# A change to a kernel

A Trainium2 kernel in raw Bass. Each change is traced through the code before it is run; then its result is given, and at the end why.

## The inputs

From the reference program:

~~~python
D_MODEL = 1024
BATCH = 1
SEQ = 1024
DEPTH = 1
DEC_BATCH = 8
DEC_SEQ = 1
PAST_LEN = 8192
PAGE_SIZE = 128
CONV_DIM = D_MODEL // 2
CONV_GROUPS = 8
CONV_WIDTH = 3
N_HEADS = 8
V_HEAD_DIM = (D_MODEL - CONV_DIM) // N_HEADS
QK_NOPE_DIM = 64
QK_ROPE_DIM = 32
Q_RANK = 384
KV_RANK = 256
MIX_DIM = CONV_DIM + N_HEADS * V_HEAD_DIM
IN_DIM = 3 * CONV_DIM + Q_RANK + KV_RANK + QK_ROPE_DIM
D_FF = -(-8 * D_MODEL // 768) * 256
ROPE_THETA = 10000.0
Q_BLOCK = 128
LN_EPS = 1e-5
RMS_EPS = 1e-6
ALPHA = (2 * DEPTH) ** 0.25
BETA = (8 * DEPTH) ** -0.25
SM_SCALE = (QK_NOPE_DIM + QK_ROPE_DIM) ** -0.5
NEG_INF = -1e30
kernel_name = 'hymba_conv_mla_deepnorm_adaln_step'
_drawn_inputs = setup_inputs
def setup_inputs(seed: int = 0) -> dict:
    key = jax.random.key(seed)
    ks = jax.random.split(key, 26)
    f32 = jnp.float32
    n_pages = PAST_LEN // PAGE_SIZE
    n_phys = (5 * DEC_BATCH * n_pages) // 4
    def nrm(k, shape, s):
        return jax.random.normal(k, shape, f32) * s
    page_table = jax.random.permutation(ks[5], n_phys)[:DEC_BATCH * n_pages].reshape(DEC_BATCH, n_pages).astype(jnp.int32)
    return {
        'x_prompt': nrm(ks[0], (BATCH, SEQ, D_MODEL), 1.0),
        'x_sample': nrm(ks[1], (DEC_BATCH, DEC_SEQ, D_MODEL), 1.0),
        'cache_latent': nrm(ks[2], (DEPTH, n_phys, PAGE_SIZE, KV_RANK), 1.0),
        'cache_k_rope': nrm(ks[3], (DEPTH, n_phys, PAGE_SIZE, QK_ROPE_DIM), 1.0),
        'state_conv': nrm(ks[4], (DEPTH, DEC_BATCH, CONV_WIDTH - 1, CONV_DIM), 1.0),
        'page_table': page_table,
        'c_prompt': nrm(ks[6], (BATCH, D_MODEL), 1.0),
        'c_sample': nrm(ks[7], (DEC_BATCH, D_MODEL), 1.0),
        'w_ada': nrm(ks[8], (DEPTH, D_MODEL, 6 * D_MODEL), 0.1 * D_MODEL ** -0.5),
        'b_ada': nrm(ks[9], (DEPTH, 6 * D_MODEL), 0.01),
        'w_in': nrm(ks[10], (DEPTH, D_MODEL, IN_DIM), D_MODEL ** -0.5),
        'conv_w': nrm(ks[11], (DEPTH, CONV_WIDTH, CONV_DIM), CONV_WIDTH ** -0.5),
        'g_q': 1.0 + nrm(ks[12], (DEPTH, Q_RANK), 0.02),
        'g_kv': 1.0 + nrm(ks[13], (DEPTH, KV_RANK), 0.02),
        'w_uq': nrm(ks[14], (DEPTH, Q_RANK, N_HEADS, QK_NOPE_DIM + QK_ROPE_DIM), Q_RANK ** -0.5),
        'w_uk': nrm(ks[15], (DEPTH, KV_RANK, N_HEADS, QK_NOPE_DIM), KV_RANK ** -0.5),
        'w_uv': nrm(ks[16], (DEPTH, KV_RANK, N_HEADS, V_HEAD_DIM), KV_RANK ** -0.5),
        'w_o': nrm(ks[17], (DEPTH, MIX_DIM, D_MODEL), BETA * MIX_DIM ** -0.5),
        'ln1_g': 1.0 + nrm(ks[18], (DEPTH, D_MODEL), 0.02),
        'ln1_b': nrm(ks[19], (DEPTH, D_MODEL), 0.01),
        'w_gate': nrm(ks[20], (DEPTH, D_MODEL, D_FF), D_MODEL ** -0.5),
        'w_up': nrm(ks[21], (DEPTH, D_MODEL, D_FF), D_MODEL ** -0.5),
        'w_down': nrm(ks[22], (DEPTH, D_FF, D_MODEL), BETA * D_FF ** -0.5),
        'ln2_g': 1.0 + nrm(ks[23], (DEPTH, D_MODEL), 0.02),
        'ln2_b': nrm(ks[24], (DEPTH, D_MODEL), 0.01),
    }
def setup_inputs(seed=0):
    import zlib
    import numpy as np
    out = dict(_drawn_inputs(seed))
    spreads = {}
    factors = {'cache_latent': 8.0,
     'cache_k_rope': 8.0,
     'g_q': 8.0,
     'g_kv': 2.703,
     'ln1_g': 2.79,
     'ln1_b': 5.432,
     'ln2_g': 2.904,
     'ln2_b': 5.696}
    for name, (base, spread) in spreads.items():
        noise = np.random.default_rng([zlib.crc32(name.encode()), seed]).standard_normal(out[name].shape)
        drawn = base * np.exp(spread * noise) if base else spread * noise
        out[name] = __import__('jax').numpy.asarray(drawn.astype(out[name].dtype))
    for name, factor in factors.items():
        out[name] = (out[name] * factor).astype(out[name].dtype)
    return out
~~~

## The kernel

This version passes the check below. Parts that the changes do not touch are left out, as marked.

~~~python
from contextlib import ExitStack
import concourse.bass as bass
from concourse import mybir
F32 = mybir.dt.float32
F32R = mybir.dt.float32r
I32 = mybir.dt.int32
U32 = mybir.dt.uint32
ALU = mybir.AluOpType
ACT = mybir.ActivationFunctionType
AX_X = mybir.AxisListType.X
P = 128
D = 1024
KD = D // P
SEQ = 1024
NS = 8
# ... lines 16 to 18 left out
H = 8
NOPE, ROPE, HD, VD = 64, 32, 96, 64
QR, KVR = 384, 256
KQ, KV = QR // P, KVR // P
FF = 2816
PAGE = 128
PAST = 8192
NPG = PAST // PAGE
NAT = QR + KVR + ROPE
# ... lines 28 to 32 left out
class Order:
    def __init__(self, eng, sem, base=0):
        self.eng, self.sem, self.base, self.n = eng, sem, base, 0
    def mark(self, ins):
        self.n += 1
        ins.then_inc(self.sem, 1)
        return self
    def wait(self):
        self.eng.wait_ge(self.sem, self.base + self.n)
    def then(self, ins):
        self.mark(ins).wait()
def wait(eng, sem, value):
    if not isinstance(value, int) or value > 0:
        eng.wait_ge(sem, value)
# ... lines 47 to 50 left out
        self.ps = ctx.enter_context(nc.psum_tensor("ps", [P, 8, 512], F32))
# ... lines 52 to 65 left out
TOK = 16
NGR = NS * PAST // (P * TOK)
GPS = NGR // NS
PARTS = 4
OW = KVR + 2
RING = 6
FIRST, LATER = 4, 8
LOADS = [("chunk", n) for n in range(FIRST)]
for _g in range(NGR):
# ... lines 75 to 78 left out
def phase_sample(core, io, S):
    nc = core.nc
    with ExitStack() as scope:
# ... lines 82 to 84 left out
        ps, ident, modT = core.ps, core.ident, core.modT
        ring = sb("ring", [P, RING, TOK * KVR])
        kraw = sb("kr_raw", [P, RING, TOK, ROPE])
        turned_rows = sb("rows_T", [P, 2 * TOK * (KVR + ROPE)])
        n0, n1, n2 = KD * NAT, KD * NAT + KQ * H * HD, KD * NAT + KQ * H * HD + KV * H * NOPE
        w_nat = turned_rows[:, 0:n0].rearrange("p (k n) -> p k n", n=NAT)
        w_uq = turned_rows[:, n0:n1].rearrange("p (k n) -> p k n", n=H * HD)
        w_uk = turned_rows[:, n1:n2].rearrange("p (k n) -> p k n", n=H * NOPE)
        n3 = 2 * TOK * KVR
        latT = turned_rows[:, 0:n3].rearrange("p (a i b n) -> p a i b n", a=2, i=TOK, b=8)
        krT = turned_rows[:, n3:].rearrange("p (a i n) -> p a i n", a=2, i=TOK)
# ... lines 96 to 116 left out
        wukT = o_flat[0:NOPE, 0:H * KV * P].rearrange("p (h k r) -> p h k r", h=H, k=KV)
        sq = sb("sq_s", [NS, QR])
        stat = sb("stat_s", [NS, 6])
        cqn = sb("cqn_s", [NS, QR])
        cqT = sb("cqT_s", [P, KQ, NS])
        new_latT = sb("latT_s", [P, KV, NS])
        q = sb("q_s", [NS, H, HD])
        qr_in = sb("qr_in", [NS, H, ROPE])
        kr_in = sb("kr_in", [NS, ROPE])
        t1 = sb("t1_s", [NS, H, 16])
        t2 = sb("t2_s", [NS, H, 16])
        qT = sb("qT_s", [HD, H, NS])
        q_lat = sb("q_lat", [P, P])
        q_pick = sb("q_pick", [P, 4, P])
        p_sb = sb("p_sb", [P, 4, 4, 32])
        pT = sb("p_T", [P, 2, 4, 4, 32])
        m4 = sb("m4", [P, 2, GPS])
        e4 = sb("e4", [P, 2, GPS])
        o_row = sb("o_row", [P, 2, OW])
        lat_s, kr_s, s_new, q32, zk, idx = S["lat_s"], S["kr_s"], S["s_new"], S["q32"], S["zk"], S["idx"]
        TILES_AT, PTURN, PO, SUM, MOD = range(4), 4, 5, 6, 7
        c_in, b_in, x_in, wn_in, wq_in, small_in = (sem(n) for n in (
            "c_in", "b_in", "x_in", "w_nat_in", "w_uq_in", "small_in"))
        wk_in = sem("w_uk_in")
        ada_in = [sem(f"ada_in{j}") for j in range(FIRST)]
        lat_in = [sem(f"lat_in{j}") for j in range(RING)]
        kraw_in = [sem(f"kraw_in{j}") for j in range(RING)]
        row_out, ada_turned, padded, gather_set = sem("row_out"), sem("ada_turned"), sem("padded"), sem("gather_set")
        ada_sum, mod_out, ident_ok, idx_ok = sem("ada_sum"), sem("mod_out"), S["ident_ok"], sem("idx_ok")
        act1, pe1, dve1, out1 = sem("act1"), sem("pe1"), sem("dve1"), sem("out1")
        dve1_order, kn_read = sem("dve1_order"), sem("kn_read")
        turned, scored, s_out, summed, weighed, pT_clear = (sem(n) for n in (
            "rows_turned", "scored", "s_out", "s_summed", "weighed", "pT_clear"))
        mx_out, exp_out, p_turned, pT_out = (sem(n) for n in ("mx_out", "exp_out", "p_turned", "pT_out"))
        o_out, top_out, e_out, merging, merged = (sem(n) for n in ("o_out", "top_out", "e_out", "merging", "merged"))
        o_free = [sem("o_free0"), sem("o_free1")]
        merged_last, last_order = sem("merged_last"), sem("last_order")
        w_in_nat = io["w_in"][0].rearrange("(k p) n -> p k n", p=P)[:, :, 3 * CONV:]
        w_ada = io["w_ada"][0].rearrange("(k p) n -> p k n", p=P)
        lat_rows_d = io["cache_latent"].rearrange("l n (g i) d -> (l n g) (i d)", i=TOK)
        kr_rows_d = io["cache_k_rope"].rearrange("l n (g i) d -> (l n g) (i d)", i=TOK)
# ... lines 158 to 166 stand in the diff
        def buffer(kind, n):
            return ring[:, PLACE[kind, n] % RING]
        def chunk(n):
            return buffer("chunk", n).rearrange("p (k c) -> p k c", c=512)
        def rows_of(g):
            return buffer("group", g).rearrange("p (i d) -> p i d", d=KVR)
        def wait_free(eng, kind, n):
            u = PLACE[kind, n]
            if u >= RING:
                used, m = LOADS[u - RING]
                eng.wait_ge(ada_sum if used == "chunk" else weighed, m + 1)
        def chunk_at(t):
            n = FIRST + (t - 5) // 3
            return n if t >= 5 and t % 3 == 2 and n < FIRST + LATER else None
        def mod_row(n):
            return 1 + n % 2 if n < FIRST else MOD
        with nc.Block() as block:
            @block.sync
            def _(sp):
                sp.dma_start(crow[0:NS, :], io["c_sample"]).then_inc(c_in, 16)
                sp.dma_start(crow[NS:NS + 1, :], io["c_prompt"]).then_inc(c_in, 16)
                sp.dma_start(brow[:], io["b_ada"].rearrange("l (m p) -> (l m) p", p=P)).then_inc(b_in, 16)
                def store(s):
                    if s == NS - 1:
                        sp.wait_ge(merged_last, 1)
                    else:
                        sp.wait_ge(merged, s + 1)
                    stored_at = S["last_stored"] if s == NS - 1 else o_free[s % 2]
                    for j in range(PARTS):
                        sp.dma_start(io["o_scratch"][s, j], row_of(s)[32 * j:32 * j + H, :]).then_inc(stored_at, 16)
                stored = 0
                for n in range(FIRST + LATER):
                    while n >= FIRST and 3 * (n - FIRST) + 1 > GPS * stored + 9:
                        store(stored)
                        stored += 1
                    if n == FIRST:
                        sp.wait_ge(dve1, V["kr"])
                        sp.dma_start(io["new_latent_sample"].rearrange("l b s r -> (l b s) r"), lat_s[:]).then_inc(out1, 16)
                        sp.dma_start(io["new_k_rope_sample"].rearrange("l b s r -> (l b s) r"), kr_s[:]).then_inc(out1, 16)
                    wait_free(sp, "chunk", n)
# ... lines 207 to 213 left out
            def _(pool):
# ... lines 215 to 237 left out
                for g in range(NGR):
                    wait_free(pool, "group", g)
                    if g >= RING:
                        pool.wait_ge(weighed, g - RING + 1)
                    ap = idx[:, g:g + 1].bitcast(U32)
                    pool.indirect_dma_start(buffer("group", g), None, lat_rows_d,
                                            bass.IndirectOffsetOnAxis(ap=ap, axis=0),
                                            bounds_check=n_rows - 1).then_inc(lat_in[g % RING], 16)
                    pool.indirect_dma_start(kraw[:, g % RING].rearrange("p i d -> p (i d)"), None, kr_rows_d,
                                            bass.IndirectOffsetOnAxis(ap=ap, axis=0),
                                            bounds_check=n_rows - 1).then_inc(kraw_in[g % RING], 16)
# ... lines 249 to 252 left out
            def _(act):
                act.dma_start(xs[:], io["x_sample"].rearrange("b s d -> (b s) d")).then_inc(x_in, 16)
                act.dma_start(w_uk, io["w_uk"][0].rearrange("(k p) h d -> p k (h d)", p=P)).then_inc(wk_in, 16)
# ... lines 256 to 268 left out
                act.wait_ge(pe1, E["proj_part"])
                act.activation(nat_part[:, 0:QR], ps[:, 3, 0:QR], ACT.Copy)
                act.activation(nat_part[:, QR:], ps[:, 4, 0:NAT - QR], ACT.Copy).then_inc(act1, 1)
                act.wait_ge(pe1, E["proj"])
# ... lines 273 to 275 left out
                act.wait_ge(dve1, V["mean"])
                act.activation(stat[:, 4:6], stat[:, 2:4], ACT.Sqrt).then_inc(act1, 1)
                for t in range(SLOTS):
                    g = t - 3
                    if 0 <= g < NGR:
# ... lines 281 to 285 left out
                    if 0 <= g < NGR:
# ... lines 287 to 300 left out
                    for half in range(2):
                        g = t - 1
                        if 0 <= g < NGR:
                            act.wait_ge(scored, g + 1)
# ... lines 305 to 307 left out
                        if half == 0 and 0 <= g < NGR:
# ... lines 309 to 316 left out
            def _(pe):
# ... lines 318 to 321 left out
                last.then_inc(pe1, 1)
# ... lines 323 to 327 left out
                last.then_inc(pe1, 1)
                pe.wait_ge(wk_in, 16)
                for b in range(4):
                    for j in range(4):
                        h, k = 2 * b + j // 2, j % 2
                        last = pe.transpose(ps[0:NOPE, 4 + b, j * P:(j + 1) * P], w_uk[:, k, h * NOPE:(h + 1) * NOPE], ident[:])
                    last.then_inc(pe1, 1)
                pe.wait_ge(dve1, V["cT"])
# ... lines 336 to 346 left out
                    last.then_inc(ada_sum, 1)
                def turn_mod(n):
                    bank = 0 if n < FIRST else MOD
                    pe.wait_ge(row_out, n + 1)
                    wait(pe, mod_out, n)
                    if n == 0:
                        pe.wait_ge(gather_set, 1)
                    for m in range(4):
                        last = pe.matmul(ps[:, bank, m * 9:m * 9 + 9], mod_part[:, n % 2, m * P:(m + 1) * P], gather4[:],
                                         start=True, stop=True)
                    last.then_inc(ada_turned, 1)
                for n in range(FIRST):
                    modulate(n)
                    if n:
                        turn_mod(n - 1)
                turn_mod(FIRST - 1)
                pe.wait_ge(wn_in, 16)
                pe.wait_ge(dve1, V["uT"])
                for k in range(KD):
                    at = 32 * (k % 4)
                    pe.matmul(ps[at:at + 32, 3, 0:QR], uT[:, k, :], w_nat[:, k, 0:QR], start=k < 4, stop=k >= 4)
                for k in range(KD):
                    at = 32 * (k % 4)
                    last = pe.matmul(ps[at:at + 32, 4, 0:NAT - QR], uT[:, k, :], w_nat[:, k, QR:], start=k < 4, stop=k >= 4)
                last.then_inc(pe1, 1)
                pe.wait_ge(act1, A["nat_part"])
                pe.matmul(ps[0:NS, 3, 0:QR], gather4[:, 0:NS], nat_part[:, 0:QR], start=True, stop=True)
                pe.matmul(ps[0:NS, 4, 0:NAT - QR], gather4[:, 0:NS], nat_part[:, QR:], start=True, stop=True).then_inc(pe1, 1)
                pe.wait_ge(dve1, V["cqn"])
                for k in range(KQ):
                    last = pe.transpose(ps[:, 5, k * NS:(k + 1) * NS], cqn[:, k * P:(k + 1) * P], ident[0:NS, 0:NS])
                last.then_inc(pe1, 1)
                pe.wait_ge(dve1, V["kr"])
                for k in range(KV):
                    last = pe.transpose(ps[:, 4, k * NS:(k + 1) * NS], lat_s[:, k * P:(k + 1) * P], ident[0:NS, 0:NS])
                last.then_inc(pe1, 1)
                pe.wait_ge(wq_in, 16)
                pe.wait_ge(dve1, V["cqT"])
                for k in range(KQ):
                    for b in range(2):
# ... lines 387 to 392 stand in the diff
                last.then_inc(pe1, 1)
                pe.wait_ge(dve1, V["qT"])
                for k in range(KV):
                    for h in range(H):
                        last = pe.matmul(ps[:, 6, (k * H + h) * NS:(k * H + h + 1) * NS], wukT[:, h, k, :],
                                         qT[0:NOPE, h, :], start=True, stop=True)
                last.then_inc(pe1, 1)
                pe.wait_ge(dve1, V["q_lat"])
# ... lines 401 to 413 stand in the diff
                            for c in range(4):
                                b = 4 * half + c
                                pe.matmul(ps[32 * c:32 * c + 32, a, :], q32[rows, s, b, :], latT[rows, g % 2, :, b, :],
                                          start=half == 0, stop=False)
                    for a in TILES_AT:
                        rows = slice(32 * a, 32 * a + 32)
                        k_rope = krT[rows, g % 2].rearrange("p i n -> p (i n)")
                        for c in range(4):
                            at = slice(c * P, (c + 1) * P)
                            last = pe.matmul(ps[32 * c:32 * c + 32, a, at], zk[rows, s, :], k_rope[:, at], start=False, stop=True)
                    last.then_inc(scored, 1)
                def add_up(g):
                    wait(pe, exp_out, g)
                    for a in TILES_AT:
                        if a % 2 == 0:
                            pe.wait_ge(s_out, 2 * g + a // 2 + 1)
                        for c in range(4):
                            last = pe.matmul(ps[32 * c:32 * c + 32, SUM, a * P:(a + 1) * P], minus[:],
                                             s_sb[:, a, c * P:(c + 1) * P], start=a == 0, stop=a == 3)
                    last.then_inc(summed, 1)
                def turn_p(g):
                    pe.wait_ge(exp_out, g + 1)
                    wait(pe, pT_out, g)
                    for i in range(4):
                        last = pe.transpose(ps[:, PTURN, i * P:(i + 1) * P], p_sb[:, i].rearrange("p a n -> p (a n)"), ident[:])
                    last.then_inc(p_turned, 1)
                def weigh(g):
                    pe.wait_ge(pT_out, g + 1)
                    wait(pe, o_out, g)
                    for i in range(4):
                        for c in range(4):
                            last = pe.matmul(ps[32 * c:32 * c + 32, PO, 0:KVR], pT[:, g % 2, i, c, :],
                                             rows_of(g)[:, 4 * c + i, :], start=i == 0, stop=i == 3)
                    last.then_inc(weighed, 1)
                for t in range(NGR + 3):
                    if 0 <= t - 3:
                        weigh(t - 3)
                    if chunk_at(t) is not None:
                        modulate(chunk_at(t))
                    if 0 <= t - 2 < NGR:
                        add_up(t - 2)
                    if 0 <= t - 1 < NGR:
# ... lines 456 to 458 left out
                    if 0 <= t - 2 < NGR:
                        turn_p(t - 2)
            @block.vector
            def _(dve):
                order = Order(dve, dve1_order)
                for z in (q32, zk):
                    order.mark(dve.memset(z[:], 0.0))
# ... lines 466 to 469 left out
                order.mark(dve.tensor_scalar(S["row"][:], S["row"][:], PAGE // TOK - 1, None, ALU.bitwise_and))
                order.then(dve.tensor_scalar(S["idx"][:], S["pt"][:], PAGE // TOK, None, ALU.mult))
                dve.tensor_tensor(S["idx"][:], S["idx"][:], S["row"][:].to_broadcast([P, NGR]), ALU.add).then_inc(idx_ok, 1)
                dve.wait_ge(ident_ok, 2)
                order.mark(dve.tensor_tensor(gather4[:], ident[:, 0:9], ident[:, 32:41], ALU.add))
                order.then(dve.tensor_tensor(gather_half[:], ident[:, 64:73], ident[:, 96:105], ALU.add))
                dve.tensor_tensor(gather4[:], gather4[:], gather_half[:], ALU.add).then_inc(gather_set, 1)
                dve.wait_ge(pe1, E["bxT"])
                order.mark(dve.tensor_copy(bT[:], ps[:, 3, 128:176]))
                dve.tensor_copy(xT[:].rearrange("p k s -> p (k s)"), ps[:, 3, 256:320]).then_inc(dve1, 1)
                dve.wait_ge(padded, 2)
                dve.tensor_copy(cT[:, :, 0:NS + 1], ps[:, 0, 0:72].rearrange("p (k s) -> p k s", s=9)).then_inc(dve1, 1)
                for b in range(4):
                    dve.wait_ge(pe1, E["wukT0"] + b)
                    last = dve.tensor_copy(wukT[:, 2 * b:2 * b + 2].rearrange("p h k r -> p (h k r)"), ps[0:NOPE, 4 + b, :])
                last.then_inc(dve1, 1)
                order.mark(dve.tensor_copy(q_pick[:].rearrange("p b (a d) -> p b a d", a=4),
                                           ident[:].rearrange("p (b d) -> p b d", b=4).unsqueeze(2).to_broadcast([P, 4, 4, 32])))
                order.mark(dve.tensor_tensor(minus[:], ident[:, 0:32], ident[:, 32:64], ALU.add))
                order.then(dve.tensor_tensor(minus_half[:], ident[:, 64:96], ident[:, 96:128], ALU.add))
                order.then(dve.scalar_tensor_tensor(minus[:], minus[:], -1.0, minus_half[:], ALU.mult, ALU.subtract))
                dve.memset(pT[:], 0.0).then_inc(pT_clear, 1)
                for b in range(2):
                    dve.memset(o_row[:, b], 0.0).then_inc(o_free[b], 64)
                def mod(n):
                    dve.wait_ge(ada_turned, n + 1)
                    bank = 0 if n < FIRST else MOD
                    dve.tensor_tensor(modT[:, n * 4:n * 4 + 4, :], ps[:, bank, 0:36].rearrange("p (m c) -> p m c", c=9),
                                      bT[:, n * 4:n * 4 + 4].unsqueeze(2).to_broadcast([P, 4, 9]), ALU.add).then_inc(mod_out, 1)
                for n in range(FIRST):
                    mod(n)
                dve.wait_ge(mod_out, FIRST)
                order.then(dve.tensor_scalar(modT[:, KD:2 * KD], modT[:, KD:2 * KD], 1.0, None, ALU.add))
                dve.wait_ge(dve1, V["bxT"])
                order.then(dve.tensor_tensor(xT[:], xT[:], modT[:, KD:2 * KD, 0:NS], ALU.mult))
                dve.tensor_tensor(uT[:, :, 0:NS], xT[:], modT[:, 0:KD, 0:NS], ALU.add).then_inc(dve1, 1)
                dve.wait_ge(act1, A["sq_kv"])
                dve.wait_ge(small_in, 48)
                order.mark(dve.tensor_scalar(stat[:, 2:3], stat[:, 0:1], 1.0 / QR, RMS_EPS, ALU.mult, ALU.add))
                dve.tensor_scalar(stat[:, 3:4], stat[:, 1:2], 1.0 / KVR, RMS_EPS, ALU.mult, ALU.add).then_inc(dve1, 1)
                dve.wait_ge(act1, A["root"])
                order.then(dve.reciprocal(stat[:, 4:6], stat[:, 4:6]))
                dve.scalar_tensor_tensor(cqn[:], ps[0:NS, 3, 0:QR], stat[:, 4:5], g_q[:], ALU.mult, ALU.mult).then_inc(dve1, 1)
                dve.scalar_tensor_tensor(lat_s[:], ps[0:NS, 4, 0:KVR], stat[:, 5:6], g_kv[:], ALU.mult, ALU.mult).then_inc(dve1, 1)
                order.then(dve.tensor_copy(kr_in[:], ps[0:NS, 4, KVR:KVR + ROPE]))
                cos, sin = cs[:, 0:16], cs[:, 16:32]
                order.mark(dve.tensor_tensor(t1[:, 0], kr_in[:, 0:16], cos, ALU.mult))
                order.mark(dve.tensor_tensor(t1[:, 1], kr_in[:, 16:32], cos, ALU.mult))
                order.mark(dve.tensor_tensor(t2[:, 0], kr_in[:, 16:32], sin, ALU.mult))
                order.then(dve.tensor_tensor(t2[:, 1], kr_in[:, 0:16], sin, ALU.mult))
                order.mark(dve.tensor_tensor(kr_s[:, 0:16], t1[:, 0], t2[:, 0], ALU.subtract))
                dve.tensor_tensor(kr_s[:, 16:32], t1[:, 1], t2[:, 1], ALU.add).then_inc(dve1, 1)
                dve.wait_ge(dve1, V["kr"])
                order.wait()
                dve.wait_ge(pe1, E["cqT"])
# ... lines 525 to 530 stand in the diff
                    order.mark(dve.tensor_scalar(qr_in[:, 4 * b:4 * b + 4], src[:, :, NOPE:], SM, None, ALU.mult))
                    order.mark(dve.tensor_scalar(q[:, 4 * b:4 * b + 4, 0:NOPE], src[:, :, 0:NOPE], SM, None, ALU.mult))
                order.wait()
                cosb, sinb = (x.unsqueeze(1).to_broadcast([NS, H, 16]) for x in (cos, sin))
                order.mark(dve.tensor_tensor(t1[:], qr_in[:, :, 0:16], cosb, ALU.mult))
                order.then(dve.tensor_tensor(t2[:], qr_in[:, :, 16:32], sinb, ALU.mult))
                order.then(dve.tensor_tensor(q[:, :, NOPE:NOPE + 16], t1[:], t2[:], ALU.subtract))
                order.mark(dve.tensor_tensor(t1[:], qr_in[:, :, 16:32], cosb, ALU.mult))
                order.then(dve.tensor_tensor(t2[:], qr_in[:, :, 0:16], sinb, ALU.mult))
                dve.tensor_tensor(q[:, :, NOPE + 16:], t1[:], t2[:], ALU.add).then_inc(dve1, 1)
                dve.wait_ge(dve1, V["q"])
                dve.wait_ge(pe1, E["qT"])
                dve.tensor_copy(qT[:].rearrange("p h s -> p (h s)"), ps[0:HD, 5, 0:H * NS]).then_inc(dve1, 1)
# ... lines 544 to 565 stand in the diff
                    if 0 <= g < NGR:
                        dve.wait_ge(summed, g + 1)
# ... lines 568 to 579 stand in the diff
                        order.mark(dve.tensor_copy(kn[:, :, 0:NOPE], ps[0:NS, MOD, :].rearrange("p (h d) -> p h d", d=NOPE)))
                        order.then(dve.tensor_copy(kn[:, :, NOPE:], kr_s[:].unsqueeze(1).to_broadcast([NS, H, ROPE])))
                        order.then(dve.tensor_tensor(prod, q[:], kn, ALU.mult))
                        dve.tensor_reduce(s_new[:], prod, AX_X, ALU.add).then_inc(kn_read, 1)
                    if t % GPS == 2 and t > GPS:
                        s = t // GPS - 1
                        dve.wait_ge(o_free[s % 2], 64 * (s // 2 + 1))
                        dve.wait_ge(mx_out, GPS * (s + 1))
                        dve.tensor_reduce(o_row[:, s % 2, KVR + 1:], m4[:, s % 2], AX_X, ALU.min).then_inc(top_out, 1)
                dve.wait_ge(mod_out, FIRST + LATER)
                order.mark(dve.tensor_scalar(modT[:, 2 * KD:3 * KD], modT[:, 2 * KD:3 * KD], 1.0, None, ALU.add))
                order.then(dve.tensor_scalar(modT[:, 4 * KD:], modT[:, 4 * KD:], 1.0, None, ALU.add))
                final, parts = row_of(NS - 1)[:, 0:KVR + 1], o_all[:, (NS - 1) % 2]
                step = Order(dve, last_order)
                dve.wait_ge(e_out, NS)
                dve.wait_ge(o_out, NGR)
                step.then(dve.tensor_scalar(final, parts[:, 0], e4[:, (NS - 1) % 2, 0:1], None, ALU.mult))
                for f in range(1, GPS):
                    last = dve.scalar_tensor_tensor(final, parts[:, f], e4[:, (NS - 1) % 2, f:f + 1], final, ALU.mult, ALU.add)
                    if f < GPS - 1:
                        step.then(last)
                last.then_inc(merged_last, 1)
class DecodeJoin:
    def __init__(self, core, scope, S):
        self.core, self.lat_s, self.s_new, self.last_stored = core, S["lat_s"], S["s_new"], S["last_stored"]
        self.rows_in, self.top_out, self.e_out, self.normed, self.turned, self.oT_out, self.valued, self.done = (
            core.lasting_sem("join_" + n) for n in ("rows_in", "top", "e", "normed", "turned", "oT", "valued", "done"))
        self.order = core.lasting_sem("join_order")
        self.fetches = NS + 2 * H
    def make_room(self, over, w_uv):
        self.w_uv = w_uv
        self.rows, self.lat_rows, self.s_rows, self.m_all, self.m_top, self.e_all, self.fin, self.den, self.oT = over(
            ("o_rows", [NS * H, PARTS, OW], F32), ("lat_rows", [NS * H, KVR], F32), ("s_rows", [NS * H, 1], F32),
            ("m_all", [NS * H, PARTS + 1], F32), ("m_top", [NS * H, 1], F32), ("e_all", [NS * H, PARTS + 1], F32),
            ("o_fin", [NS * H, KVR + 1], F32), ("den", [NS * H, 1], F32), ("oT_s", [P, KV, NS, H], F32))
    def fetch(self, eng, io):
        eng.wait_ge(self.last_stored, 64)
        for s in range(NS):
            eng.dma_start(self.rows[s * H:(s + 1) * H], io["o_scratch"][s].rearrange("f h w -> h f w")).then_inc(self.rows_in, 16)
        for h in range(H):
            eng.dma_start(self.lat_rows[h::H, :], self.lat_s[:]).then_inc(self.rows_in, 16)
            eng.dma_start(self.s_rows[h::H, :], self.s_new[:, h:h + 1]).then_inc(self.rows_in, 16)
    def weigh(self, dve):
        order = Order(dve, self.order)
        m_all, m_top, e_all, fin = self.m_all, self.m_top, self.e_all, self.fin
        dve.wait_ge(self.rows_in, 16 * self.fetches)
        order.mark(dve.tensor_scalar(m_all[:, 0:PARTS], self.rows[:, :, KVR + 1], -1.0, None, ALU.mult))
# ... lines 627 to 630 left out
        order.mark(dve.tensor_scalar(fin[:, 0:KVR], self.lat_rows[:], e_all[:, PARTS:], None, ALU.mult))
# ... lines 632 to 639 left out
    def turn(self, pe, bank):
        pe.wait_ge(self.normed, 1)
        for k in range(KV):
            last = pe.transpose(self.core.ps[:, bank, k * 64:(k + 1) * 64], self.fin[:, k * P:(k + 1) * P],
                                self.core.ident[0:64, 0:64])
        last.then_inc(self.turned, 1)
    def copy_turned(self, dve, bank):
        dve.wait_ge(self.turned, 1)
        dve.tensor_copy(self.oT[:].rearrange("p k s h -> p (k s h)"), self.core.ps[:, bank, 0:KV * 64]).then_inc(self.oT_out, 1)
    def value(self, pe, bank):
        pe.wait_ge(self.oT_out, 1)
        for h in range(H):
            for k in range(KV):
                last = pe.matmul(self.core.ps[0:VD, bank, h * NS:(h + 1) * NS], self.w_uv[:, k, h * VD:(h + 1) * VD],
                                 self.oT[:, k, :, h], start=k == 0, stop=k == KV - 1)
        last.then_inc(self.valued, 1)
    def copy_values(self, dve, bank):
        dve.wait_ge(self.valued, 1)
        for odd in range(2):
            src = self.core.ps[0:VD, bank, 0:H * NS].rearrange("p (k o s) -> p k o s", o=2, s=NS)[:, :, odd, :]
            dve.tensor_copy(self.core.attn_sT[VD * odd:VD * odd + VD], src).then_inc(self.done, 1)
def split_passes(left, right):
    return ((left[0], right[0]), (left[0], right[1]), (left[1], right[0]))
def phase_input(core, io, M):
    nc = core.nc
    ps, ident, modT, U, Mc = core.ps, core.ident, core.modT, M["U"], M["Mc"]
    sem = core.sem
    NT = SEQ // P
    HALF = KD // 2
    with ExitStack() as scope:
# ... lines 670 to 676 left out
        (w_uv,) = over(("w_uv_s", [P, KV, H * VD], F32))
# ... lines 678 to 699 left out
        turned, t_hi, t_lo, shifted, order_s, st_turned = (sem(n) for n in (
# ... lines 701 to 706 left out
        w_nat, cqT, latT, krT = M["w_nat"], M["cqT"], M["latT"], M["krT"]
# ... lines 708 to 725 left out
        with nc.Block() as block:
# ... lines 727 to 774 left out
            def _(pe):
# ... lines 776 to 783 left out
                def turn(t):
# ... lines 785 to 791 left out
                    for k in range(KV):
                        pe.transpose(ps[:, TB + 1, k * P:(k + 1) * P], cn[:, t % 2, QR + k * P:QR + (k + 1) * P], ident[:])
                    pe.transpose(ps[0:ROPE, TB + 1, 256:384], cn[:, t % 2, QR + KVR:], ident[:]).then_inc(turned, 1)
                def project(t):
                    pe.wait_ge(u_lo, 2 * t + 2)
                    wait(pe, normed, t - 1)
                    for b, at in ((0, slice(0, QR)), (1, slice(QR, NAT))):
# ... lines 799 to 846 left out
            def token_cols(t):
                return slice(t * P, (t + 1) * P)
            @block.scalar
            def _(act):
# ... lines 851 to 856 left out
                def hi(t):
                    act.wait_ge(turned, t + 1)
                    act.activation(cqT[:, 0, :, token_cols(t)], ps[:, TB, 0:QR].rearrange("p (k n) -> p k n", n=P), ACT.Copy)
                    act.activation(latT[:, 0, :, token_cols(t)], ps[:, TB + 1, 0:KVR].rearrange("p (k n) -> p k n", n=P), ACT.Copy).then_inc(t_hi, 1)
# ... lines 861 to 924 left out
            def _(dve):
# ... lines 926 to 940 left out
                def lo(t):
                    dve.wait_ge(t_hi, t + 1)
                    tok = token_cols(t)
                    order.mark(dve.tensor_copy(krT[ROPE * 2:ROPE * 3, 0, tok], ps[0:ROPE, TB + 1, 256:384]))
                    order.mark(dve.tensor_tensor(cqT[:, 1, :, tok], ps[:, TB, 0:QR].rearrange("p (k n) -> p k n", n=P),
                                                 cqT[:, 0, :, tok].bitcast(F32), ALU.subtract))
                    order.then(dve.tensor_tensor(latT[:, 1, :, tok], ps[:, TB + 1, 0:KVR].rearrange("p (k n) -> p k n", n=P),
                                                 latT[:, 0, :, tok].bitcast(F32), ALU.subtract))
                    dve.tensor_tensor(krT[ROPE * 2:ROPE * 3, 1, tok], ps[0:ROPE, TB + 1, 256:384],
                                      krT[ROPE * 2:ROPE * 3, 0, tok].bitcast(F32), ALU.subtract).then_inc(t_lo, 1)
# ... lines 951 to 967 left out
                order.mark(dve.tensor_copy(stT[:].rearrange("p c s j -> p (c s j)"), ps[:, TB, 0:64]))
                order.mark(dve.tensor_copy(cwT[:].rearrange("p c j -> p (c j)"), ps[:, TB, 64:76]))
# ... lines 970 to 974 left out
                usorder.mark(dve.tensor_tensor(U[:, 1, :, SEQ:], u_s[:], U[:, 0, :, SEQ:].bitcast(F32), ALU.subtract))
                dve.wait_ge(norm_in, 48)
                for t in range(NT):
# ... lines 978 to 982 left out
                    order.mark(dve.tensor_scalar(st[:, 2:3], st[:, 0:1], 1.0 / QR, RMS_EPS, ALU.mult, ALU.add))
                    dve.tensor_scalar(st[:, 3:4], st[:, 1:2], 1.0 / KVR, RMS_EPS, ALU.mult, ALU.add).then_inc(mean, 1)
                    order.mark(dve.tensor_copy(kin[:], ps[:, b + 1, KVR:KVR + ROPE]))
                    if t >= 2:
                        dve.wait_ge(turned, t - 1)
# ... lines 988 to 990 left out
                    order.mark(dve.tensor_tensor(t1[:, 0], kin[:, 0:16], cos, ALU.mult))
                    order.mark(dve.tensor_tensor(t1[:, 1], kin[:, 16:32], cos, ALU.mult))
                    order.mark(dve.tensor_tensor(t2[:, 0], kin[:, 16:32], sin, ALU.mult))
                    order.then(dve.tensor_tensor(t2[:, 1], kin[:, 0:16], sin, ALU.mult))
                    order.mark(dve.tensor_tensor(c[:, QR + KVR:QR + KVR + 16], t1[:, 0], t2[:, 0], ALU.subtract))
                    order.mark(dve.tensor_tensor(c[:, QR + KVR + 16:], t1[:, 1], t2[:, 1], ALU.add))
                    dve.wait_ge(root, t + 1)
                    order.then(dve.reciprocal(st[:, 4:6], st[:, 4:6]))
                    order.mark(dve.scalar_tensor_tensor(c[:, 0:QR], ps[:, b, 0:QR], st[:, 4:5], gq[:], ALU.mult, ALU.mult))
# ... lines 1000 to 1017 left out
                for n in range(NC):
# ... lines 1019 to 1022 left out
                    if n % 3 == 1:
# ... lines 1024 to 1030 left out
                        corder_.mark(dve.tensor_copy(kept[:, k], ci[:, SEQ:SEQ + 2 + NS]))
                        corder_.mark(dve.tensor_scalar(hy[:, 0:SEQ], ci[:, 0:SEQ], cwT[:, k, 0:1], None, ALU.mult))
                        corder_.then(dve.tensor_scalar(hy[:, SEQ:], stT[:, k, :, 0], cwT[:, k, 0:1], None, ALU.mult))
                        corder_.mark(dve.scalar_tensor_tensor(hy[:, 0:SEQ], ci[:, 1:SEQ + 1], cwT[:, k, 1:2], hy[:, 0:SEQ], ALU.mult, ALU.add))
# ... lines 1035 to 1048 left out
def phase_prompt_attention(core, io, M):
    nc = core.nc
    ps, ident = core.ps, core.ident
    sem = core.sem
    cqT, latT, krT, Ma = M["cqT"], M["latT"], M["krT"], M["Ma"]
    NT = SEQ // P
    SLOT3 = 3
    with ExitStack() as scope:
# ... lines 1057 to 1060 left out
        V = sb("V", [P, SLOT3, NT, P], F32R)
# ... lines 1062 to 1064 left out
        ukv2 = sb("ukv_hl", [P, 2, 2, KV, P], F32R)
        raw = sb("uqkv_raw", [P, 2 * KV * P])
        uq = raw[:, 0:KQ * P].rearrange("p (k n) -> p k n", n=P)
        def ukv(i):
            return (raw[:] if i else prob[:, 1, 0:2 * KV * P]).rearrange("p (a k n) -> p a k n", a=2, k=KV)
# ... lines 1070 to 1083 left out
        scored, top_out, exp_out, inv_out = (sem("pa_" + n) for n in ("scored", "top_out", "exp", "inv"))
        turned, pt_hi, pt_lo, weighed = (sem("pa_" + n) for n in ("turned", "pt_hi", "pt_lo", "weighed"))
# ... lines 1086 to 1117 left out
        with nc.Block() as block:
            @block.sync
            def _(sp):
                uq_d = io["w_uq"][0].rearrange("(k p) h d -> p k h d", p=P)
                uk_d = io["w_uk"][0].rearrange("(k p) h d -> p k (h d)", p=P)
                uv_d = io["w_uv"][0].rearrange("(k p) h d -> p k (h d)", p=P)
                def load_q(j):
                    if j:
                        sp.wait_ge(*((uq_lo, j) if j % 2 else (kv_lo, j // 2 + 1)))
                    for dst, src in ((slice(0, HD), slice(0, HD)), (slice(HD, HD + 16), slice(NOPE + 16, HD)),
                                     (slice(HD + 16, P), slice(NOPE, NOPE + 16))):
                        sp.dma_start(uq[:, :, dst], uq_d[:, :, j, src]).then_inc(uq_in, 16)
# ... lines 1130 to 1142 left out
            def _(pool):
# ... lines 1144 to 1148 left out
                pool.tensor_copy(KT[NOPE:HD, :, 2, :], krT[NOPE:HD].bitcast(F32)).then_inc(const_set, 1)
                def rotary(item):
                    kind, g, c, bank = item
                    tok = slice(c * 512, (c + 1) * 512)
# ... lines 1153 to 1169 left out
            def _(act):
# ... lines 1171 to 1180 left out
                def item_hi(item):
                    kind, i, c, bank = item
                    act.wait_ge(proj, INDEX[item] + 1)
                    tok = slice(c * 512, (c + 1) * 512)
# ... lines 1185 to 1190 left out
                    if kind == "v":
                        for hh in range(2):
                            last = act.activation(V[:, (2 * i + hh) % SLOT3, 4 * c:4 * c + 4, 0:VD],
# ... lines 1194 to 1199 left out
                def exp(u):
                    n = (QB[u % 8] + 1) * P
                    act.wait_ge(top_out, u + 1)
                    if u >= 2:
                        act.wait_ge(turned, OF_UNIT[u - 2][-1] + 1)
                    act.activation(prob[:, u % 2, 0:n], flat[:, 1024 * (u % 2):1024 * (u % 2) + n], ACT.Exp, bias=top[:, u % 4:u % 4 + 1],
                                   scale=-1.0, accum_out=sums[:, u:u + 1]).then_inc(exp_out, 1)
                def hi(u):
                    for b in OF_UNIT[u]:
                        k0, n = BATCHES[b][1:]
                        act.wait_ge(turned, b + 1)
# ... lines 1211 to 1223 left out
                act.activation(KT[NOPE:HD, :, 1, :], krT[NOPE:HD].bitcast(F32), ACT.Copy).then_inc(const_set, 1)
# ... lines 1225 to 1249 left out
            def _(pe):
                last_in = {}
                def project(item):
# ... lines 1253 to 1261 left out
                    if kind == "q":
                        pe.wait_ge(uq_lo, i + 1)
                        j = 0
                        for k in range(KQ):
                            for w, x in split_passes([uq2[:, hl, k] for hl in range(2)],
                                                     [cqT[:, hl, k, c * 512:(c + 1) * 512] for hl in range(2)]):
                                last = pe.matmul(ps[:, bank, :], w, x, start=j == 0, stop=j == 3 * KQ - 1)
                                j += 1
                    if kind == "k":
                        pe.wait_ge(kv_lo, i + 1)
                        j = 0
                        for k in range(KV):
                            for w, x in split_passes([ukv2[:, hl, 0, k] for hl in range(2)],
                                                     [latT[:, hl, k, c * 512:(c + 1) * 512] for hl in range(2)]):
                                last = pe.matmul(ps[:, bank, :], w, x, start=j == 0, stop=j == 3 * KV - 1)
                                j += 1
                    if kind == "v":
                        for tt in range(4):
                            t = 4 * c + tt
                            j = 0
                            for k in range(KV):
                                for x, w in split_passes([latT[:, hl, k, t * P:(t + 1) * P] for hl in range(2)],
                                                         [ukv2[:, hl, 1, k] for hl in range(2)]):
                                    last = pe.matmul(ps[:, bank, tt * P:(tt + 1) * P], x, w, start=j == 0, stop=j == 3 * KV - 1)
                                    j += 1
                    last.then_inc(proj, 1)
                def score(u):
# ... lines 1289 to 1303 left out
                    last.then_inc(scored, 1)
                def turn(u):
                    pe.wait_ge(exp_out, u + 1)
                    for b in OF_UNIT[u]:
# ... lines 1308 to 1312 left out
                        last.then_inc(turned, 1)
                def weigh(k):
# ... lines 1315 to 1320 left out
                    for kb in range(blocks):
                        q0 = P if kb == blocks - 1 else 0
                        for hl in range(2):
                            pe.matmul(ps[:, OUT, q0:2 * P], V[:, g % SLOT3, kb, :], PT[k % 2][:, hl, kb, q0:],
# ... lines 1325 to 1342 left out
            def _(dve):
# ... lines 1344 to 1350 left out
                def item_lo(item):
                    kind, i, c, bank = item
                    tok = slice(c * 512, (c + 1) * 512)
# ... lines 1354 to 1367 left out
                    if kind == "v":
                        dve.wait_ge(v_hi, count(item))
                        for hh in range(2):
                            at = V[:, (2 * i + hh) % SLOT3, 4 * c:4 * c + 4, :]
# ... lines 1372 to 1374 left out
                def least(u):
                    n = (QB[u % 8] + 1) * P
                    dve.wait_ge(scored, u + 1)
# ... lines 1378 to 1396 left out
                dve.tensor_copy(KT[NOPE:HD, :, 0, :], krT[NOPE:HD].bitcast(F32)).then_inc(const_set, 1)
# ... lines 1398 to 1428 left out
class Norm:
    def __init__(self, core, sb, name, x_rows, g, b, banks, buffers, pool_cols):
        self.core, self.banks, self.x_rows = core, banks, x_rows
# ... lines 1432 to 1441 left out
        self.gb_in, self.x_in, self.turned = s("gb_in"), [s(f"x_in{j}") for j in range(nb)], s("turned")
        self.summed, self.var, self.root_out, self.normed = s("summed"), s("var"), s("root"), s("normed")
        self.scaled, self.done, self.order = s("scaled"), s("done"), s("order")
# ... lines 1445 to 1453 left out
    def turn(self, pe, t, zT):
# ... lines 1455 to 1460 left out
        last.then_inc(self.turned, 1)
    def stats(self, dve, t, freed=None):
# ... lines 1463 to 1465 left out
        dve.wait_ge(self.turned, t + 1)
# ... lines 1467 to 1495 left out
    def sum(self, dve, t, freed):
        rows, s = TILES[t][1], t % self.nb
        b = self.banks[t % len(self.banks)]
        dve.wait_ge(self.turned, t + 1)
# ... lines 1500 to 1515 left out
    def affine(self, eng, t, on_pool, cols=None, first=0):
        rows, s = TILES[t][1], t % self.nb
        cols = slice(0, cols or self.pool_cols) if on_pool else slice(self.pool_cols, D)
# ... lines 1519 to 1530 left out
def phase_output_ffn(core, io, M):
    nc = core.nc
    ps, ident, modT = core.ps, core.ident, core.modT
# ... lines 1534 to 1537 left out
    with ExitStack() as outer:
# ... lines 1539 to 1602 left out
        with nc.Block() as block:
# ... lines 1604 to 1805 left out
            def _(act):
# ... lines 1807 to 1861 left out
                for c, (t0, tn) in enumerate(CH):
                    for m in range(KD):
# ... lines 1864 to 1867 left out
                        if c == 2:
                            if m == 0:
                                act.wait_ge(norm1.turned, 3)
# ... lines 1871 to 2052 left out
def build(nc, io):
    with ExitStack() as ctx:
        core = Core(nc, ctx)
# ... lines 2056 to 2059 left out
        with decode_scope:
            def sb(name, shape, dt=F32):
                return decode_scope.enter_context(nc.sbuf_tensor(name, shape, dt))
            S = dict(new_token, kr_s=sb("kr_s", [NS, ROPE]),
                     q32=sb("q_lat32", [P, NS, 8, 32]), zk=sb("q_rope32", [P, NS, 32]),
                     pt=sb("pt", [P, NGR], I32), row=sb("row", [P, 1], I32), idx=sb("idx", [P, NGR], I32),
# ... lines 2066 to 2069 left out
def prompt(core, io, new_token):
# ... lines 2071 to 2074 left out
    M = dict(Mc=Mc, Ma=Ma, Xh=(Mc, Ma), X=lambda hl, k: (Mc, Ma)[k // KC][:, hl, k % KC, :],
             Mc_flat=c_flat, w_nat=[f[:, 0:KD * NAT].rearrange("p (k n) -> p k n", n=NAT) for f in (c_flat, a_flat)],
             krT=a_flat[:, KD * NAT:KD * NAT + 2 * SEQ].rearrange("p (a t) -> p a t", a=2),
             conv_kept=core.sb("conv_kept", [P, KC, 2 + NS]))
    with ExitStack() as scope:
        def sb(name, shape, dt=F32):
            return scope.enter_context(nc.sbuf_tensor(name, shape, dt))
        M["cqT"], M["latT"] = sb("cqT_hl", [P, 2, KQ, SEQ], F32R), sb("latT_hl", [P, 2, KV, SEQ], F32R)
        with ExitStack() as inner:
            M["U"] = inner.enter_context(nc.sbuf_tensor("U", [P, 2, KD, TT], F32R))
            M["stateT"] = inner.enter_context(nc.sbuf_tensor("stateT", [P, KC, NS, 2], F32))
            M["convT"] = inner.enter_context(nc.sbuf_tensor("convT", [P, KC, 3], F32))
# ... lines 2087 to 2098 left out
_INS = ['x_prompt', 'x_sample', 'cache_latent', 'cache_k_rope', 'state_conv', 'page_table', 'c_prompt', 'c_sample',
        'w_ada', 'b_ada', 'w_in', 'conv_w', 'g_q', 'g_kv', 'w_uq', 'w_uk', 'w_uv', 'w_o', 'ln1_g', 'ln1_b',
# ... lines 2101 to 2124 left out
~~~

## The check

Each version is built for the chip and then run in the instruction-level simulator with its race detector on. The run must end, and the outputs must be finite and agree with the reference within bounds. A version can fail by a data race, a semaphore race, a deadlock, NaN or inf, wrong values, a read of memory that it has not written, or a refusal by the build. The simulator fills memory that was never written with NaN and refuses most reads of bytes that still belong to an earlier tile.

## Change 1, to the kernel above

~~~diff
--- before.py
+++ after.py
@@ -158,9 +158,9 @@
         n_rows = lat_rows_d.shape[0]
         A = {n: i + 1 for i, n in enumerate(["silu_c", "nat_part", "sq_q", "sq_kv", "root"])}
         E = {n: i + 1 for i, n in enumerate(["cT", "bxT", "wukT0", "wukT1", "wukT2", "wukT3", "proj_part", "proj",
-                                             "cqT", "latT", "q", "qT", "q_lat", "q_blocks", "k_new"])}
+                                             "cqT", "latT", "q", "k_new", "qT", "q_lat", "q_blocks"])}
         V = {n: i + 1 for i, n in enumerate(["bxT", "cT", "wukT", "uT", "mean", "cqn", "lat", "kr",
-                                             "cqT", "latT", "q", "qT", "q_lat"])}
+                                             "cqT", "latT", "q", "qT", "q_lat", "q_set"])}
         SLOTS = NGR + 6
         def row_of(s):
             return o_row[:, s % 2]
@@ -387,6 +387,10 @@
                         last = pe.matmul(ps[32 * b:32 * b + NS, 6, 0:384], cqT[:, k, :], w_uq[:, k, b * 384:(b + 1) * 384],
                                          start=k == 0, stop=k == KQ - 1)
                 last.then_inc(pe1, 1)
+                pe.wait_ge(dve1, V["latT"])
+                for k in range(KV):
+                    last = pe.matmul(ps[0:NS, MOD, :], new_latT[:, k, :], w_uk[:, k, :], start=k == 0, stop=k == KV - 1)
+                last.then_inc(pe1, 1)
                 pe.wait_ge(dve1, V["q"])
                 for h in range(H):
                     last = pe.transpose(ps[0:HD, 5, h * NS:(h + 1) * NS], q[:, h, :], ident[0:NS, 0:NS])
@@ -401,13 +405,12 @@
                 for b in range(4):
                     last = pe.matmul(ps[:, 2, b * P:(b + 1) * P], q_pick[:, b, :], q_lat[:], start=True, stop=True)
                 last.then_inc(pe1, 1)
-                for k in range(KV):
-                    last = pe.matmul(ps[0:NS, MOD, :], new_latT[:, k, :], w_uk[:, k, :], start=k == 0, stop=k == KV - 1)
-                last.then_inc(pe1, 1)
                 def score(g):
                     s = g // GPS
                     pe.wait_ge(turned, g + 1)
                     wait(pe, s_out, 2 * g)
+                    if g == 0:
+                        pe.wait_ge(dve1, V["q_set"])
                     for half in range(2):
                         for a in TILES_AT:
                             rows = slice(32 * a, 32 * a + 32)
@@ -525,6 +528,17 @@
                 dve.tensor_copy(cqT[:].rearrange("p k s -> p (k s)"), ps[:, 5, 0:KQ * NS]).then_inc(dve1, 1)
                 dve.wait_ge(pe1, E["latT"])
                 dve.tensor_copy(new_latT[:].rearrange("p k s -> p (k s)"), ps[:, 4, 0:KV * NS]).then_inc(dve1, 1)
+                def turn_rows(g, c):
+                    at = slice(4 * c, 4 * c + 4)
+                    dve.transpose(latT[:, g % 2, at].rearrange("p i b n -> p (i b n)"),
+                                  rows_of(g)[:, at].rearrange("p i d -> p (i d)"))
+                def turn_keys(g):
+                    dve.wait_ge(kraw_in[g % RING], 16 * (g // RING + 1))
+                    dve.transpose(krT[:, g % 2].rearrange("p i n -> p (i n)"),
+                                  kraw[:, g % RING].rearrange("p i d -> p (i d)")).then_inc(turned, 1)
+                dve.wait_ge(lat_in[0], 16)
+                for c in range(3):
+                    turn_rows(0, c)
                 dve.wait_ge(pe1, E["q"])
                 for b in range(2):
                     src = ps[32 * b:32 * b + NS, 6, 0:384].rearrange("p (h d) -> p h d", d=HD)
@@ -544,22 +558,23 @@
                 src = ps[NOPE:HD, 5, 0:H * NS].rearrange("p (h s) -> p s h", s=NS)
                 for r in range(4):
                     order.mark(dve.tensor_copy(zk[32 * r:32 * r + 32, :, 0:H], src))
+                turn_rows(0, 3)
+                dve.wait_ge(pe1, E["k_new"])
+                turn_keys(0)
+                dve.wait_ge(lat_in[1], 16)
+                for c in range(3):
+                    turn_rows(1, c)
                 dve.wait_ge(pe1, E["q_lat"])
                 dve.tensor_copy(q_lat[:], ps[:, 6, 0:P]).then_inc(dve1, 1)
                 dve.wait_ge(pe1, E["q_blocks"])
                 for k in range(KV):
                     src = ps[:, 2, :].rearrange("p (b k h s) -> p k s b h", b=4, k=KV, h=H)[:, k]
-                    order.mark(dve.tensor_copy(q32[:, :, 4 * k:4 * k + 4, 0:H], src))
-                order.wait()
-                dve.wait_ge(pe1, E["k_new"])
-                def turn_rows(g, c):
-                    at = slice(4 * c, 4 * c + 4)
-                    dve.transpose(latT[:, g % 2, at].rearrange("p i b n -> p (i b n)"),
-                                  rows_of(g)[:, at].rearrange("p i d -> p (i d)"))
+                    last = dve.tensor_copy(q32[:, :, 4 * k:4 * k + 4, 0:H], src)
+                last.then_inc(dve1, 1)
                 for t in range(SLOTS):
-                    if t < NGR:
+                    if 2 <= t < NGR:
                         dve.wait_ge(lat_in[t % RING], 16 * (t // RING + 1))
-                        wait(dve, scored, t - 1)
+                        dve.wait_ge(scored, t - 1)
                         turn_rows(t, 0)
                         turn_rows(t, 1)
                     g = t - 2
@@ -568,12 +583,11 @@
                         if g % GPS == 0:
                             wait(dve, e_out, g // GPS - 1)
                         dve.tensor_reduce(m4[:, g // GPS % 2, g % GPS:g % GPS + 1], ps[:, SUM, :], AX_X, ALU.min).then_inc(mx_out, 1)
-                    if t < NGR:
+                    if 2 <= t < NGR:
                         turn_rows(t, 2)
+                    if 1 <= t < NGR:
                         turn_rows(t, 3)
-                        dve.wait_ge(kraw_in[t % RING], 16 * (t // RING + 1))
-                        dve.transpose(krT[:, t % 2].rearrange("p i n -> p (i n)"),
-                                      kraw[:, t % RING].rearrange("p i d -> p (i d)")).then_inc(turned, 1)
+                        turn_keys(t)
                     if chunk_at(t) is not None:
                         mod(chunk_at(t))
                     if t == 1:
~~~

### Trace

1. The hunks in order.
 - Tables: `k_new` moves to sit after `q` in `E`, and `V` gains `q_set` at the end. This touches `pe1` and `dve1` counts.
 - PE: the `k_new` matmuls (bank 7, reading `new_latT` and `w_uk`) move up behind a wait on `V["latT"]`.
 - PE: the old `k_new` block goes, and `score(0)` gains a wait on `V["q_set"]`.
 - DVE: `turn_rows` and the new `turn_keys` are defined earlier. Group 0 parts 0 to 2 are turned before the `E["q"]` wait.
 - DVE: group 0 part 3, its keys, and group 1 parts 0 to 2 are turned after the `zk` copies. The `q32` copies lose their order marks and gain `dve1`. `order.wait()` goes.
 - Loop: parts 0 to 2 run for t >= 2, and part 3 and the keys for t >= 1.

2. Counts on `pe1`. In `E`: cT 1, bxT 2, wukT0 to wukT3 3 to 6, proj_part 7, proj 8, cqT 9, latT 10, q 11, k_new 12, qT 13, q_lat 14, q_blocks 15. PE program order after `q` is k_new, qT, q_lat, q_blocks, one increment each. The table matches.

3. Counts on `dve1`: bxT 1, cT 2, wukT 3, uT 4, mean 5, cqn 6, lat 7, kr 8, cqT 9, latT 10, q 11, qT 12, q_lat 13, q_set 14. The new `last.then_inc(dve1, 1)` stands after the `q_lat` copy's increment, so it is the fourteenth. Older names keep their values, so waits in unseen lines that use them are unaffected.

4. Overlay in `turned_rows`, in elements. `w_nat` is 0:5376 (8*672), `w_uq` 5376:7680 (3*768), `w_uk` 7680:8704 (2*512). `latT` buffer 0 is 0:4096 and buffer 1 is 4096:8192. `krT` buffer 0 is 8192:8704 and buffer 1 is 8704:9216. One `turn_rows` call writes 4*256 = 1024 elements.

5. Does the early `turn_rows(0, 0..2)` destroy live weights? It writes 0:3072, inside `w_nat`. Its last readers are the projection matmuls that end with `proj` = 8. DVE has already passed `dve.wait_ge(pe1, E["cqT"])`, value 9, and even `E["latT"]`, value 10. PE itself waited on `wn_in`, so the weight DMA is ordered too.

6. `turn_rows(0, 3)` writes 3072:4096, still `w_nat`. `turn_keys(0)` writes 8192:8704, the upper half of `w_uk`. Could `k_new` still be reading it? `dve.wait_ge(pe1, E["k_new"])` stands directly before, at value 12, after the last printed read of `w_uk`. That position is right.

7. `turn_rows(1, 0..2)` writes 4096:7168, the tail of `w_nat` and much of `w_uq`. The reader of `w_uq` is the `q` group (11), and 12 has been passed. At t = 1, `turn_rows(1, 3)` writes 7168:8192, covering the last of `w_uq` and half of `w_uk`; both are dead by 12. `turn_keys(1)` writes 8704:9216, beyond the three weight views; lines 96 to 116 are not printed, and they could name other views.

8. The moved `k_new` reads `new_latT`, written by DVE with increment 10; `pe.wait_ge(dve1, V["latT"])` asks for that. `w_uk` was waited for through `wk_in`. Bank 7 previously held the wukT3 transposes, which DVE read before count 3. Between `k_new` and the copy at t == 1, PE writes banks 5, 6 and 2, then score banks 0 to 3. MOD is next written by `modulate(4)`, at `chunk_at(5)`. Its guard is in omitted lines, but DVE's read stays in the same loop slot.

9. Is the read of bank 7 into `kn` still ordered, now that the old wait is gone from just before the loop? DVE passed count 12 earlier in its own program, before `turn_keys(0)`. That covers it.

10. Removed `order.wait()`: it used to hold the turns, and so `turned`, until `zk` and `q32` were written. Now `turned` = 1 may come before `q32` exists. Does `score(0)` then read zeros? The line `if g == 0: pe.wait_ge(dve1, V["q_set"])` sits before its first matmul. Value 14 is raised by the k = 1 copy. The k = 0 copy and four `zk` copies have no `dve1` increment of their own. The Trainium skill's PSUM page calls the Vector queue strict FIFO; by itself that is an issue statement. The Vector page's drain says the next op does not start until the pipe empties, yet warns this is not a data-visibility fence between DVE ops.

11. That warning concerns a DVE reader with no semaphore. Here PE waits on a completion increment of a later DVE op. The passing kernel relies on that form under the race detector: four `wukT` copies with only `last.then_inc(dve1, 1)`, and the four `turn_rows` writes published only by the key transpose's `turned`. The new `q_set` has that shape, with the `q_lat` copy and two semaphore waits between the `zk` copies and it.

12. Bank 2: `q_blocks` fills it, both `q32` copies read it, and `score(0)` overwrites it at a = 2. The same `q_set` wait precedes that write. Without it this would be a collision, since `turned` no longer implies it. The wait is there.

13. Order bookkeeping: `Order.n` counts only marks made, so dropping two marks lowers later thresholds by the same two. The `zk` marks stay pending until the next `order.then` at t == 1, which waits for the total. Only DVE increments this semaphore in the printed lines.

14. Deadlock. DVE blocks on `lat_in[0]` before `q`. The gather needs `idx_ok`, raised early, and ring place 4, under RING = 6, since four chunks precede the groups. Group 1's exact place is in omitted lines 75 to 78; were it 6, it would need `ada_sum` >= 1, already reached during the first chunks. Pool lines 215 to 237 are not printed.

15. PE meanwhile: `k_new` needs 10, already raised before that block. qT needs 11, which follows group 0's first turns. DVE next waits for 12 (done), then `q_lat` 14, which needs only `V["qT"]` = 12, raised before the `zk` copies. `q_blocks` needs 13. Then 14 is raised. No cycle.

16. Gather semaphores: turning groups 0 and 1 waits for 16 on `lat_in[0]`, `lat_in[1]`, and `turn_keys` for 16 on `kraw_in[0]`, `kraw_in[1]`. The second gather on a slot comes only after `weighed` >= g - RING + 1. A value of 16 has only one meaning then.

17. Loop by hand. t = 0 turns nothing. t = 1 finishes group 1, `turned` = 2. t = 2 waits `scored` >= 1 before overwriting buffer 0, as before. t = 16 waits 48 on `lat_in[4]` and `scored` >= 15. t = 31 waits 96 on `lat_in[1]` and `scored` >= 30, finishing with `turned` = 32. Each group gets four parts and one key turn. For t >= 2 the order against `summed` is unchanged.

18. Operands: the transposes are the old SBUF forms, and `k_new` fills 512 fp32 columns, one bank. No space grows.

19. Weighing: no fault follows from the printed lines. The riskiest access is `score(0)` reading `q32` and `zk` and overwriting bank 2, closed by the wait on `V["q_set"]`. Next is `turn_keys(0)` over `w_uk`, closed by the `E["k_new"]` wait. The remaining doubt lies in unseen views and Pool lines. The forecast is a pass.

Verdict before the run: it passes the check (chance of passing: 90 in 100).

### Result

The version passed the check. It also gave the right result on a Trainium2 chip.

## Why change 1 passed

A near version failed with a data race:

~~~text
PsumBankConflict: PSUM bank conflict (core 0): DVE READ(ps) and the earlier PE WRITE(ps) both use PSUM bank 2, partitions 0-31, and nothing orders them: the earlier instruction is PE instruction #149 and engine DVE is only synchronized with PE instructions through #140.
Prior Instruction I-1179 :  PE Matmult out=[dt.float32@ps_set+1024:[[4096, 32], [1, 512]]] in=[dt.float32@rows_T_set+589824:[[9216, 32], [256, 16], [1, 32]], dt.float32@q_lat32_set+131072:[[2048, 32], [1, 32]]] start_tensor_calc=True stop_tensor_calc=False tile_size=(32, 32) tile_position=(64, 0) 
[cut]
~~~

From that version to this one:

~~~diff
--- before.py
+++ after.py
@@ -161,5 +161,5 @@
                                              "cqT", "latT", "q", "k_new", "qT", "q_lat", "q_blocks"])}
         V = {n: i + 1 for i, n in enumerate(["bxT", "cT", "wukT", "uT", "mean", "cqn", "lat", "kr",
-                                             "cqT", "latT", "q", "qT", "q_lat"])}
+                                             "cqT", "latT", "q", "qT", "q_lat", "q_set"])}
         SLOTS = NGR + 6
         def row_of(s):
@@ -410,4 +410,6 @@
                     pe.wait_ge(turned, g + 1)
                     wait(pe, s_out, 2 * g)
+                    if g == 0:
+                        pe.wait_ge(dve1, V["q_set"])
                     for half in range(2):
                         for a in TILES_AT:
@@ -568,6 +570,6 @@
                 for k in range(KV):
                     src = ps[:, 2, :].rearrange("p (b k h s) -> p k s b h", b=4, k=KV, h=H)[:, k]
-                    order.mark(dve.tensor_copy(q32[:, :, 4 * k:4 * k + 4, 0:H], src))
-                order.wait()
+                    last = dve.tensor_copy(q32[:, :, 4 * k:4 * k + 4, 0:H], src)
+                last.then_inc(dve1, 1)
                 for t in range(SLOTS):
                     if 2 <= t < NGR:
~~~

The weakest place is the start of `score(0)`. Change 1 runs `turn_keys(0)`, which raises `turned`, before the `q32` copies read bank 2. In the starting kernel `order.wait()` stood between those copies and the first turn, so `turned` implied that they were done. That link is gone. The line `pe.wait_ge(dve1, V["q_set"])` replaces it: value 14 is raised by the second `q32` copy.

The near version kept `order.mark` and `order.wait()` on the copies, but these hold only DVE, and PE had no such wait. Its message names DVE reading bank 2 against PE #149, with DVE synchronized through #140. After `q_blocks`, likely #140, eight matmuls fill banks 0 and 1. The ninth is a = 2, c = 0: bank 2, partitions 0-31, input rows from 64, as `tile_position=(64, 0)` shows.

The deciding rule is on the PSUM skill page: two engines on one bank and quadrant must be ordered. The message applies it. The same missing wait would also let PE read `q32` too early, which the message does not report. The weight overlay holds because `dve.wait_ge(pe1, E["k_new"])` precedes the write over `w_uk`. The near version on a chip: not run.

The trace in hindsight. The forecast was right. Step 12 decided it, with step 10: bank 2, a = 2 and the `q_set` wait match the near message.

Step 5 is false in "the projection matmuls that end with `proj` = 8": the last readers of `w_nat` end with `proj_part` = 7, and `proj` reads `nat_part`. Step 11 is false in "two semaphore waits between the `zk` copies and it": there are five (`k_new`, `kraw_in[0]`, `lat_in[1]`, `q_lat`, `q_blocks`), plus five transposes. Neither changes the finding.

Steps 7, 8 and 14 leaned on left-out lines (views, the `modulate` guard, ring places and Pool code). The simulator pass settles those doubts for its checks, and the chip gave the right result.

To carry over. When a change raises a semaphore earlier in a queue, list every access it used to cover for the waiting engine and now no longer does, PSUM reads of banks that engine writes next included, and find for each what orders it now, as the one wait on `V["q_set"]` does here for both `q32` copies. A same-engine order wait does not hold the other engine.
